# A change to a kernel

A Trainium2 kernel in Tile. Each change is traced through the code before it is run; then its result is given, and at the end why.

## The inputs

From the reference program:

~~~python
D_MODEL = 2048
BATCH = 1
SEQ = 256
DEPTH = 2
N_A_LAYERS = DEPTH // 2
N_B_LAYERS = DEPTH - N_A_LAYERS
SSM_GROUP = 16
SSM_GROUPS = D_MODEL // SSM_GROUP
SSM_STATE = 64
SCAN_CHUNK = 128
HEAD_DIM = 128
N_HEADS = D_MODEL // HEAD_DIM
DILATION_CFG = ((128, 1), (512, 4), (2048, 16))
N_GROUPS = len(DILATION_CFG)
ATTN_BLOCK = 128
D_FF = -(-8 * D_MODEL // (3 * 256)) * 256
EPS = 1e-6
kernel_name = 'yoco_s5_dilated_window_hybrid'
_drawn_inputs = setup_inputs
def setup_inputs(seed: int = 0) -> dict:
    key = jax.random.key(seed)
    ks = jax.random.split(key, 24)
    f32 = jnp.float32
    d = D_MODEL
    qkv_w = N_HEADS * HEAD_DIM
    nrm = lambda k, shape, scale: jax.random.normal(k, shape, f32) * scale
    n_idx = jnp.arange(SSM_STATE, dtype=f32)
    x = jax.random.normal(ks[0], (BATCH, SEQ, d), f32)
    mix_norm = 1.0 + nrm(ks[1], (DEPTH, d), 0.02)
    ffn_norm = 1.0 + nrm(ks[2], (DEPTH, d), 0.02)
    ssm_a_re = -0.5 + nrm(ks[3], (N_A_LAYERS, SSM_GROUPS, SSM_STATE), 0.01)
    ssm_a_im = math.pi * n_idx + nrm(ks[4], (N_A_LAYERS, SSM_GROUPS, SSM_STATE), 0.01)
    ssm_log_dt = jax.random.uniform(ks[5], (N_A_LAYERS, SSM_GROUPS), f32, math.log(1e-3), math.log(1e-1))
    ssm_b_re = nrm(ks[6], (N_A_LAYERS, SSM_GROUPS, SSM_STATE, SSM_GROUP), SSM_GROUP ** -0.5)
    ssm_b_im = nrm(ks[7], (N_A_LAYERS, SSM_GROUPS, SSM_STATE, SSM_GROUP), SSM_GROUP ** -0.5)
    ssm_c_re = nrm(ks[8], (N_A_LAYERS, SSM_GROUPS, SSM_GROUP, SSM_STATE), SSM_STATE ** -0.5)
    ssm_c_im = nrm(ks[9], (N_A_LAYERS, SSM_GROUPS, SSM_GROUP, SSM_STATE), SSM_STATE ** -0.5)
    ssm_d = nrm(ks[10], (N_A_LAYERS, d), 1.0)
    w_glu = nrm(ks[11], (N_A_LAYERS, d, 2 * d), d ** -0.5)
    kv_norm = 1.0 + nrm(ks[12], (d,), 0.02)
    w_kv = nrm(ks[13], (d, 2 * qkv_w), d ** -0.5)
    k_norm = 1.0 + nrm(ks[14], (HEAD_DIM,), 0.02)
    w_q = nrm(ks[15], (N_B_LAYERS, d, N_GROUPS * qkv_w), d ** -0.5)
    q_norm = 1.0 + nrm(ks[16], (N_B_LAYERS, N_GROUPS, HEAD_DIM), 0.02)
    w_o = nrm(ks[17], (N_B_LAYERS, qkv_w, d), qkv_w ** -0.5)
    w_gate_up = nrm(ks[18], (DEPTH, d, 2 * D_FF), d ** -0.5)
    w_down = nrm(ks[19], (DEPTH, D_FF, d), D_FF ** -0.5)
    return {'x': x, 'mix_norm': mix_norm, 'ffn_norm': ffn_norm,
            'ssm_a_re': ssm_a_re, 'ssm_a_im': ssm_a_im, 'ssm_log_dt': ssm_log_dt,
            'ssm_b_re': ssm_b_re, 'ssm_b_im': ssm_b_im, 'ssm_c_re': ssm_c_re, 'ssm_c_im': ssm_c_im,
            'ssm_d': ssm_d, 'w_glu': w_glu, 'kv_norm': kv_norm, 'w_kv': w_kv, 'k_norm': k_norm,
            'w_q': w_q, 'q_norm': q_norm, 'w_o': w_o, 'w_gate_up': w_gate_up, 'w_down': w_down}
def setup_inputs(seed=0):
    import zlib
    import numpy as np
    out = dict(_drawn_inputs(seed))
    spreads = {}
    factors = {'mix_norm': 5.224,
     'ffn_norm': 2.847,
     'ssm_a_re': 8.0,
     'kv_norm': 6.842,
     'k_norm': 8.0,
     'q_norm': 8.0}
    for name, (base, spread) in spreads.items():
        noise = np.random.default_rng([zlib.crc32(name.encode()), seed]).standard_normal(out[name].shape)
        drawn = base * np.exp(spread * noise) if base else spread * noise
        out[name] = jnp.asarray(drawn.astype(out[name].dtype))
    for name, factor in factors.items():
        out[name] = (out[name] * factor).astype(out[name].dtype)
    return out
~~~

## The kernel

This version passes the check below. Parts that the changes do not touch are left out, as marked.

~~~python
import itertools
import math
from contextlib import ExitStack
import numpy as np
import concourse.bacc as bacc
import concourse.bass as bass
import concourse.tile as tile
from concourse import bass_utils, mybir
from concourse._compat import with_exitstack
FP32 = mybir.dt.float32
F32R = mybir.dt.float32r
I32 = mybir.dt.int32
AF = mybir.ActivationFunctionType
ALU = mybir.AluOpType
AX = mybir.AxisListType
PSUM = bass.MemoryType.PSUM
P = 128
D = 2048
SEQ = 256
KT = 16
DFF = 5632
NF = DFF // 512
NH = 16
HD = 128
NG = 3
NR = 4
CL = 32
GI = 16
NS = 64
EPS = 1e-6
SM_SCALE = float(HD) ** -0.5
BIG = 1e30
MAGIC = 12582912.0
# ... lines 34 to 39 left out
SIN_C = [-1.66666666e-01, 8.33333133e-03, -1.98408945e-04, 2.75266386e-06, -2.39095852e-08]
COS_C = [-4.99999995e-01, 4.16666407e-02, -1.38884035e-03, 2.47618853e-05, -2.60770891e-07]
EXP_C = [1.0 / math.factorial(k) for k in range(8)]
NW = 8
WARM = 3
LEAD = 4
HALF1 = (0, 5, 1, 6, 2, 7, 4)
BSTEPS = (2, 2, 3)
class InOrder:
    def __init__(self, tc, engine):
        self.tc, self.engine = tc, engine
    def __getattr__(self, name):
        call = getattr(self.engine, name)
        return lambda *a, **k: self.tc.keep_in_program_order(call(*a, **k))
class Net:
    def __init__(self, ctx, tc, io):
        self.ctx, self.tc, self.nc, self.io = ctx, tc, tc.nc, io
        nc = self.nc
        self.const = ctx.enter_context(tc.tile_pool(name="const", bufs=1))
        self.xres = ctx.enter_context(tc.tile_pool(name="xres", bufs=2))
        self.act = ctx.enter_context(tc.tile_pool(name="act", bufs=6))
        self.ps_mm = ctx.enter_context(tc.tile_pool(name="ps_mm", bufs=4, space=PSUM))
        self.ps_tr = ctx.enter_context(tc.tile_pool(name="ps_tr", bufs=2, space=PSUM))
        self.ps_ms = ctx.enter_context(tc.tile_pool(name="ps_ms", bufs=2, space=PSUM))
        self.ident = self.const.tile([P, P], FP32, name="ident")
        self.mhalf = self.const.tile([P, 8], FP32, name="mhalf")
        nc.gpsimd.memset(self.mhalf, -0.5)
        self.now, self.todo = 0, {}
    def alloc_x(self):
        t = [self.xres.tile([P, 4, 512], FP32, name="xr", tag="xr") for _ in range(2)]
        self.x = [[t[th][:, nb] for nb in range(4)] for th in range(2)]
    def act_tile(self):
        return self.act.tile([P, 8, 2, SEQ], F32R, name="actt", tag="actt")
    def act_raw(self, shape):
        return self.act.tile(shape, FP32, name="actr", tag="actt")
    def open_weights(self):
        tc = self.tc
        self.wraw = self.ctx.enter_context(tc.tile_pool(name="wraw", bufs=3, side="right", reuse_waits="tile"))
        self.wsp = self.ctx.enter_context(tc.tile_pool(name="wsp", bufs=3, side="right", reuse_waits="tile"))
    def load_chunk(self, src, queue=None):
        raw = self.wraw.tile([P, 4, 512], FP32, name="raw")
        (queue or self.nc.sync).dma_start(out=raw, in_=src)
        return raw
    def split(self, raw, half, scalar=None, vector=None):
        r = raw[:, 2 * half:2 * half + 2]
        hi = self.wsp.tile([P, 2, 512], F32R, name="whi")
        lo = self.wsp.tile([P, 2, 512], F32R, name="wlo")
        (scalar or self.nc.scalar).copy(out=hi, in_=r)
        (vector or self.nc.vector).tensor_tensor(out=lo, in0=r, in1=hi.bitcast(FP32), op=ALU.subtract)
        return [(hi[:, k], lo[:, k]) for k in range(2)]
    def warm(self, n, src, tensor):
        ps = self.ps_tr.tile([P, P], FP32, name="tr")
        for _ in range(n):
            tensor.matmul(ps, lhsT=src, rhs=src, start=True, stop=True)
    def open_block(self, n, k0=0, ps=None):
        return [ps or [self.ps_mm.tile([P, 512], FP32, name="mm") for _ in range(2)], k0, n, k0]
    def products(self, blk, ws, lhs, tensor=None):
        ps, k, n, k0 = blk
        matmul = (tensor or self.nc.tensor).matmul
        for hi, lo in ws:
            a = lhs[k]
            for th in range(2):
                ts = slice(th * P, (th + 1) * P)
                matmul(ps[th], lhsT=a[:, 0, ts], rhs=hi, start=(k == k0), stop=False)
                matmul(ps[th], lhsT=a[:, 0, ts], rhs=lo, start=False, stop=False)
                matmul(ps[th], lhsT=a[:, 1, ts], rhs=hi, start=False, stop=(k == n - 1))
            k += 1
        blk[1] = k
    def feed(self, blk, src, lhs):
        raw = self.load_chunk(src)
        for ws in [self.split(raw, half) for half in range(2)]:
            self.products(blk, ws, lhs)
            for f in self.todo.pop(self.now, ()):
                f()
            self.now += 1
    def defer(self, n, f):
        self.todo.setdefault(self.now + n, []).append(f)
    def flush(self):
        for t in sorted(self.todo):
            for f in self.todo.pop(t):
                f()
    def block(self, srcs, lhs):
        blk = self.open_block(4 * len(srcs))
        for src in srcs:
            self.feed(blk, src, lhs)
        return blk[0]
    def residual(self, nb, ps, dst=None):
        nc = self.nc
        for th in range(2):
            nc.vector.tensor_tensor(out=(self.x[th][nb] if dst is None else dst[th]),
                                    in0=self.x[th][nb], in1=ps[th], op=ALU.add)
    def stats_begin(self):
        self.ss = [self.const.tile([P, 4], FP32, name=f"ss{th}", tag=f"ss{th}", bufs=2) for th in range(2)]
    def stats(self, work, nb):
        nc = self.nc
        for th in range(2):
            junk = work.tile([P, 512], FP32, name="junk")
            nc.scalar.activation(out=junk, in_=self.x[th][nb], func=AF.Square,
                                 accum_out=self.ss[th][:, nb:nb + 1])
    def stats_end(self):
        nc = self.nc
        rs = []
        for th in range(2):
            m = self.const.tile([P, 1], FP32, name=f"m{th}", tag=f"m{th}", bufs=2)
            r = self.const.tile([P, 1], FP32, name=f"r{th}", tag=f"r{th}", bufs=2)
            nc.vector.tensor_reduce(out=m, in_=self.ss[th], axis=AX.X, op=ALU.add)
            nc.vector.tensor_scalar(out=m, in0=m, scalar1=1.0 / D, scalar2=EPS, op0=ALU.mult, op1=ALU.add)
            nc.gpsimd.tensor_tensor(out=r, in0=m, in1=self.mhalf[:, 0:1], op=ALU.pow)
            rs.append(r)
        return rs
    def xT_part(self, nb, sets):
        nc = self.nc
        for kp in range(2):
            ps = self.ps_tr.tile([P, 2, SEQ], FP32, name="tr")
# ... lines 154 to 165 left out
    def new_lhs(self):
        t = [self.act_tile() for _ in range(2)]
        return [t[k // 8][:, k % 8] for k in range(KT)]
    def gain_tile(self, name):
        t = self.const.tile([P, KT], FP32, name=name)
        self.nc.sync.dma_start(out=t, in_=self.io[name])
        return t
    def s5_glu(self):
        tc, nc, io = self.tc, self.nc, self.io
        carry = tc.alloc_tile_pool(name="s5carry", bufs=1)
        late = tc.alloc_tile_pool(name="s5late", bufs=1)
        early = tc.alloc_tile_pool(name="s5early", bufs=1, side="right")
        V = nc.vector
        T, A, G, W, S = (InOrder(tc, e) for e in (nc.tensor, nc.scalar, nc.gpsimd, nc.vector, nc.sync))
        xc = self.act_raw([P, 32, 2, 4, GI])
        spp = early.tile([P, 3, 64], FP32, name="spp")
        nc.sync.dma_start(out=spp, in_=io["sp"])
        for q in range(2):
            nc.sync.dma_start(out=xc[:, 16 * q:16 * q + 16], in_=io["x_c"][:, 16 * q:16 * q + 16])
        ds = late.tile([P, 2, 64], FP32, name="ds")
        dmask = late.tile([P, GI], FP32, name="dmask")
        A.dma_start(out=ds, in_=io["dsk"])
        A.dma_start(out=dmask, in_=io["dmask"])
        junk = early.tile([P, 1], FP32, name="junk1")
        A.activation(out=junk, in_=self.mhalf[:, 0:1], func=AF.Square)
        pairs = early.tile([P, P], FP32, name="pairs")
        nc.sync.dma_start(out=pairs, in_=io["pairs"])
        bt = early.tile([P, 2, 64, GI], FP32, name="bt")
        gb = early.tile([P, 64, GI], FP32, name="gb")
        nc.sync.dma_start(out=gb, in_=io["gain_b"])
        for q in range(2):
            nc.sync.dma_start(out=bt[:, :, 32 * q:32 * q + 32], in_=io["b"][:, :, 32 * q:32 * q + 32])
        masks = late.tile([P, 2], FP32, name="masks")
        nc.sync.dma_start(out=masks, in_=io["masks"])
        nc.sync.dma_start(out=self.ident, in_=io["ident"])
        ct = self.xres.tile([P, 2, 64, GI], FP32, name="ct", tag="xr")
        nc.sync.dma_start(out=ct, in_=io["c"])
        zero = late.tile([P, 4 * 16 * GI], FP32, name="fpr")
        def tl(nm, n=64, dt=FP32, tag=None):
            return early.tile([P, n], dt, name=nm, **({"tag": tag} if tag else {}))
        def ts(out, i, s1, s2, o0, o1=None):
            if o1 is None:
                V.tensor_scalar(out=out, in0=i, scalar1=s1, scalar2=None, op0=o0)
            else:
                V.tensor_scalar(out=out, in0=i, scalar1=s1, scalar2=s2, op0=o0, op1=o1)
        def stt(out, i, s, j, o0, o1):
            V.scalar_tensor_tensor(out=out, in0=i, scalar=s, in1=j, op0=o0, op1=o1)
        def tt(out, i, j, o, eng=None):
            (eng or V).tensor_tensor(out=out, in0=i, in1=j, op=o)
        def run(*its):
            its = list(its)
            while its:
                for it in list(its):
                    op = next(it, None)
                    if op is None:
                        its.remove(it)
                    else:
                        op()
        def exp(out, x, nm):
            t, n, e = tl(nm + "t", tag="et"), tl(nm + "n", tag="en"), tl(nm + "e", 64, I32, "ee")
            ts(x, x, -87.0, 88.0, ALU.max, ALU.min)
            ts(t, x, LOG2E, MAGIC, ALU.mult, ALU.add)
            ts(n, t, -MAGIC, None, ALU.add)
            stt(x, n, -LN2_HI, x, ALU.mult, ALU.add)
            stt(x, n, -LN2_LO, x, ALU.mult, ALU.add)
            ts(e, n, float(2 ** 23), float(127 * 2 ** 23), ALU.mult, ALU.add)
            ts(t, x, EXP_C[7], None, ALU.mult)
            for k in range(6, 0, -1):
                stt(t, t, EXP_C[k], x, ALU.add, ALU.mult)
            stt(out, t, 1.0, e.bitcast(FP32), ALU.add, ALU.mult)
# ... lines 236 to 245 left out
        dsm = late.tile([P, GI, 64], FP32, name="dsm")
        def d_skip():
            for o in range(GI):
                yield lambda: A.activation(out=dsm[:, o], in_=ds[:, 0], func=AF.Copy, scale=dmask[:, o:o + 1])
        tt(ds[:, 0], ds[:, 0], ds[:, 1], ALU.mult, G)
        skips = d_skip()
        run(itertools.islice(skips, 13))
        ssc = early.tile([P, 2, 4], FP32, name="ssc")
        for q in range(2):
            for s in range(4):
                junk = early.tile([P, 32, GI], FP32, name="xjunk", tag="gt", bufs=3)
                A.activation(out=junk, in_=xc[:, 16 * q:16 * q + 16, :, s].rearrange("p j x i -> p (j x) i"),
                             func=AF.Square, accum_out=ssc[:, q, s:s + 1])
        ps = self.ps_ms.tile([P, 4], FP32, name="ms")
        for q in range(2):
            T.matmul(ps, lhsT=pairs, rhs=ssc[:, q], start=(q == 0), stop=(q == 1))
        rc = early.tile([P, 4], FP32, name="rc")
        self.warm(NW, pairs, T)
        A.activation(out=rc, in_=ps, func=AF.Copy, scale=1.0 / D, bias=EPS)
        G.tensor_tensor(out=rc, in0=rc, in1=self.mhalf[:, 0:4], op=ALU.pow)
        run(skips)
        lr, dt, mag = tl("lr"), tl("dt"), tl("mag")
        li = spp[:, 1]
        ldt = tl("ldt")
        V.tensor_copy(out=ldt, in_=spp[:, 2])
        exp(dt, ldt, "e1")
        ang, q, sn, cs = tl("ang"), tl("q"), tl("sn"), tl("cs")
        tt(ang, li, dt, ALU.mult)
        ts(q, ang, 1.0 / (2.0 * math.pi), MAGIC, ALU.mult, ALU.add)
        ts(q, q, -MAGIC, None, ALU.add)
        stt(ang, q, -TWO_PI_1, ang, ALU.mult, ALU.add)
        stt(ang, q, -TWO_PI_2, ang, ALU.mult, ALU.add)
        stt(ang, q, -TWO_PI_3, ang, ALU.mult, ALU.add)
        ts(ang, ang, 0.5, None, ALU.mult)
        tt(q, ang, ang, ALU.mult)
        for dst, cc in ((sn, SIN_C), (cs, COS_C)):
            ts(dst, q, cc[4], None, ALU.mult)
            for k in range(3, -1, -1):
                stt(dst, dst, cc[k], q, ALU.add, ALU.mult)
        stt(sn, sn, 1.0, ang, ALU.add, ALU.mult)
        ts(cs, cs, 1.0, None, ALU.add)
        xr = tl("xr")
        ts(lr, spp[:, 0], -1e-4, None, ALU.min)
        tt(xr, lr, dt, ALU.mult)
        exp(mag, xr, "e2")
        pz = late.tile([P, 4, 3, 64], FP32, name="pz")
        tab = self.ps_mm.tile([P, 2, 3, 64], FP32, name="mm")
        ga = [self.ps_mm.tile([P, 512], FP32, name="mm")]
        bp, bq = [self.ps_mm.tile([P, 512], FP32, name="mm") for _ in range(2)]
        ga.append(bq)
        ga = [t.rearrange("p (k m i) -> p k m i", k=2, i=GI) for t in ga]
        tab3 = bp[:, 256:448].rearrange("p (z m) -> p z m", z=3)
        tabs = [tab[:, 0], tab[:, 1], tab3]
        lam = pz[:, 0, 1:3]
        t1, t2 = tl("t1"), tl("t2")
        den, ca, cb_ = tl("den"), tl("ca"), tl("cb_")
        tt(den, lr, lr, ALU.mult)
        tt(t2, li, li, ALU.mult)
        tt(den, den, t2, ALU.add)
        V.reciprocal(out=den, in_=den)
        tt(ca, lr, den, ALU.mult)
        tt(cb_, li, den, ALU.mult)
        t3, t4 = tl("t3"), tl("t4")
        stt(t1, sn, 2.0, cs, ALU.mult, ALU.mult)
        tt(lam[:, 1], t1, mag, ALU.mult)
        stt(t3, sn, -2.0, sn, ALU.mult, ALU.mult)
        stt(lam[:, 0], t3, 1.0, mag, ALU.add, ALU.mult)
        stt(pz[:, 0, 0], t1, -1.0, mag, ALU.mult, ALU.mult)
        A.copy(out=tabs[0], in_=pz[:, 0])
        gpb = [early.tile([P, 2, 16, GI], FP32, name=f"gpb{k}") for k in range(2)]
        gqt = late.tile([P, 2, 2, 16, GI], FP32, name="gq", tag="gm", bufs=2)
        cut = lambda t, a: t[:, a:a + 128].rearrange("p (q k r m) -> p q k r m", q=2, k=2, r=2)
        fp, prq, fq, prp = cut(bp, 0), cut(bq, 0), cut(bq, 128), cut(bp, 128)
        fsc = [fp[:, 0], fq[:, 0], fp[:, 1], fq[:, 1]]
        prs = [prq[:, 0], prp[:, 0], prq[:, 1], prp[:, 1]]
        def power(t):
            pr = [bq[:, 0:128].rearrange("p (k m) -> p k m", k=2), early.tile([P, 2, 64], FP32, name="pr")]
            out, last = tabs[t] if t < 3 else pz[:, 3], pz[:, 0] if t == 1 else tabs[t - 1]
            for r in range(2):
                tt(pr[r], pz[:, 0, 1 - r:3 - r], last[:, 1 + r].unsqueeze(1).broadcast_to([P, 2, 64]), ALU.mult, W)
            tt(out[:, 1:3], pr[0], pr[1], ALU.add, W)
            W.scalar_tensor_tensor(out=out[:, 0], in0=pr[0][:, 1], scalar=-1.0, in1=pr[1][:, 1],
                                   op0=ALU.mult, op1=ALU.subtract)
        def table(out, par):
            src = pz[:, 3].rearrange("p z (q e m) -> p z q e m", q=2, e=2)
            for r in range(2):
                W.tensor_copy(out=out[:, :, :, r].rearrange("p q k m -> p k q m"), in_=src[:, 1 - r:3 - r, :, par])
        cf = late.tile([P, 3, 64], FP32, name="cform")
        def coefs():
            ni = lam[:, 1]
            stt(t1, lam[:, 0], -1.0, ca, ALU.add, ALU.mult)
            tt(t2, ni, cb_, ALU.mult)
            stt(t3, lam[:, 0], -1.0, cb_, ALU.add, ALU.mult)
            tt(t4, ni, ca, ALU.mult)
            tt(cf[:, 0], t1, t2, ALU.add)
            tt(cf[:, 1], t3, t4, ALU.subtract)
            ts(cf[:, 2], cf[:, 0], -1.0, None, ALU.mult)
        gps = [early.tile([P, 2, 16, 4, GI], FP32, name=f"gp{qr}") for qr in range(4)]
        def gain(qr, eng):
            mo = 16 * qr
            tt(gps[qr][:, :, :, 3], bt[:, :, mo:mo + 16],
               gb[:, mo:mo + 16].unsqueeze(1).broadcast_to([P, 2, 16, GI]), ALU.mult, eng)
        def scale_x(j0, n):
            for s in range(4):
                v = xc[:, j0:j0 + n, :, s].rearrange("p j x i -> p (j x) i")
                yield lambda: A.activation(out=v, in_=v, func=AF.Copy, scale=rc[:, s:s + 1])
        def scale_g(j0, n):
            v = xc[:, j0:j0 + n].rearrange("p j x s i -> p (j x) s i")
            tt(v, v, rc.unsqueeze(1).unsqueeze(3).broadcast_to([P, 2 * n, 4, GI]), ALU.mult, G)
        def u_T(h, g, pss, ys=(0, 1)):
            for j in range(8):
                for y in ys:
                    src = xc[64 * y:64 * y + 64, 16 * h + 8 * g + j].rearrange("p x s i -> p (x s i)")
                    T.transpose(out=pss[y][:, j], in_=src,
                                identity=self.ident[64 * y:64 * y + 64, 64 * y:64 * y + 64])
        def u_out(h, g, pss, ys=(0, 1)):
            for y in ys:
                for xx in range(2):
                    yield lambda: A.activation(out=ub[h][:, 8 * g:8 * g + 8, y, xx], in_=pss[y], func=AF.Copy,
                                               scale=masks[:, xx:xx + 1])
        def taps(qr, two=True):
            mo = 16 * qr
            g = gps[qr]
            def mul(s, r):
                pr = (ga, gpb)[r][s % 2 if two else 0]
                tt(pr, tabs[2 - s][:, 1 - r:3 - r, mo:mo + 16].unsqueeze(3).broadcast_to([P, 2, 16, GI]),
                   g[:, r, :, 3].unsqueeze(1).broadcast_to([P, 2, 16, GI]), ALU.mult, W)
            def add(s):
                b = s % 2 if two else 0
                tt(g[:, :, :, s], ga[b], gpb[b], ALU.add, W)
            seq = "m20 m21 m10 a2 m11 m00 a1 m01 a0" if two else "m20 m21 a2 m10 m11 a1 m00 m01 a0"
            for w in seq.split():
                if w[0] == "m":
                    yield lambda: mul(int(w[1]), int(w[2]))
                else:
                    yield lambda: add(int(w[1]))
        def taps_g(qr):
            mo = 16 * qr
            g = gps[qr]
            for s in range(2, -1, -1):
                for r in range(2):
                    tt(gqt[:, r], pz[:, 2 - s, 1 - r:3 - r, mo:mo + 16].unsqueeze(3).broadcast_to([P, 2, 16, GI]),
                       g[:, r, :, 3].unsqueeze(1).broadcast_to([P, 2, 16, GI]), ALU.mult, G)
                tt(g[:, :, :, s], gqt[:, 0], gqt[:, 1], ALU.add, G)
        def taps_T(i, warm=0):
            g, j2 = gps[i // 4], i % 4
            gtt = early.tile([P, 2, 2, P], FP32, name="gt", tag="gt", bufs=3)
            ps = self.ps_tr.tile([P, 2, 2, P], FP32, name="tr")
            for _ in range(warm):
                T.matmul(ps[:, 0, 0], lhsT=pairs, rhs=pairs, start=True, stop=True)
            for j in range(2):
                for ri in range(2):
                    T.transpose(out=ps[:, j, ri],
                                in_=g[:, ri, 4 * j2 + 2 * j:4 * j2 + 2 * j + 2].rearrange("p x s i -> p (x s i)"),
                                identity=self.ident)
            A.copy(out=gtt, in_=ps)
            return gtt
        def inject(i, gtt):
            qr, j2 = divmod(i, 4)
            st = sts[qr // 2][:, qr % 2]
            ps = self.ps_ms.tile([P, 2, 4, NS], FP32, name="ms")
            for j in range(2):
                ju = (qr % 2) * 8 + 2 * j2 + j
                for ri in range(2):
                    for y in range(2):
                        T.matmul(ps[64 * y:64 * y + 64, ri, 2 * j:2 * j + 2],
                                 lhsT=gtt[:, j, ri, 64 * y:64 * y + 64],
                                 rhs=ub[qr // 2][:, ju, y].rearrange("p x c -> p (x c)"),
                                 start=True, stop=True)
            A.copy(out=st[:, 1:64, :, 4 * j2:4 * j2 + 4], in_=ps[:, :, :, 0:63].rearrange("p r m c -> p c r m"))
        cp = carry.tile([P, 2, 64, GI], FP32, name="cp")
        def pair(out, f, src):
            pr = late.tile([P, 2, 2, 16, GI], FP32, name="fpr")
            for k in range(2):
                tt(pr[:, k], f[k].unsqueeze(3).broadcast_to([P, 2, 16, GI]), src, ALU.mult, G)
            tt(out, pr[:, :, 0], pr[:, :, 1], ALU.add, G)
        def build_c(qr):
            mo = 16 * qr
            pair(cp[:, :, mo:mo + 16], [cf[:, k:k + 2, mo:mo + 16] for k in range(2)], ct[:, :, mo:mo + 16])
        cbs = {}
        def m_operand(qr):
            for j4 in range(2):
                m0 = 16 * qr + 8 * j4
                cbs[qr, j4] = cb = early.tile([P, 2, 8, 2, GI], FP32, name="cb", tag="cb", bufs=2)
                for y in range(2):
                    yield lambda: A.activation(out=cb[:, :, :, y], in_=cp[:, :, m0:m0 + 8], func=AF.Copy,
                                               scale=masks[:, y:y + 1])
        def build_m(qr):
            ps = self.ps_ms.tile([P, GI, 16], FP32, name="ms")
            def col(j):
                for ri in range(2):
                    for xx in range(2):
                        T.matmul(ps[64 * xx:64 * xx + 64, :, 2 * j:2 * j + 2].rearrange("p o y -> p y o"),
                                 lhsT=gps[qr][:, ri, 2 * j + xx].rearrange("p s i -> p (s i)"),
                                 rhs=cbs[qr, j // 4][:, ri, 2 * (j % 4) + xx],
                                 start=(j == 0 and ri == 0), stop=False, skip_group_check=True)
            def out():
                T.matmul(ps, lhsT=self.ident, rhs=dsm[:, :, 16 * qr:16 * qr + 16], start=False, stop=True,
                         skip_group_check=True)
                A.copy(out=mt[:, 3, qr], in_=ps.rearrange("p o m -> p m o"))
                if qr % 2:
                    for t in range(3):
                        n = 16 * (t + 1)
                        for xx in range(2):
                            (S, A if qr == 3 else S)[xx].dma_start(
                                out=mt[64 * xx:64 * xx + n, t, qr - 1:qr + 1],
                                in_=mt[64 * xx + 64 - n:64 * xx + 64, 3, qr - 1:qr + 1])
# ... lines 453 to 475 left out
        def steps(n, *its):
            run(*[itertools.islice(it, 2 * n) for it in its])
        fds = {}
        def powers(qr):
            mo = 16 * qr
            for t in range(4):
                pair(fds[qr][:, t], [pz[:, t, 1 - k:3 - k, mo:mo + 16] for k in range(2)], cp[:, :, mo:mo + 16])
        def y_tiles(pool, nm):
            return [pool.tile([P, 8, 4, GI], FP32, name=nm) for _ in range(2)]
        def y_local(qr):
            pss = yl[qr]
            def col(jq):
                for y in range(2):
                    for xx in range(2):
                        T.matmul(pss[y][64 * xx:64 * xx + 64, jq],
                                 lhsT=ub[qr // 2][:, (qr % 2) * 8 + jq, y, xx],
                                 rhs=mt[:, :, qr, 2 * jq + y],
                                 start=(jq == 0), stop=False, skip_group_check=True)
            for jq in range(8):
                yield lambda: col(jq)
        def y_state(qr, c0, c1):
            st, pss = states[qr // 2], yl[qr]
            def col(jq):
                for ri in range(2):
                    for xx in range(2):
                        for y in range(2):
                            r = slice(64 * y, 64 * y + 64)
                            T.matmul(pss[y][64 * xx + c0:64 * xx + c1, jq],
                                     lhsT=st[r, qr % 2, c0:c1, ri, 2 * jq + xx],
                                     rhs=fds[qr][r, :, ri, 2 * jq + xx],
                                     start=(qr > 1 and jq == 0 and ri == 0), stop=(ri == 1), skip_group_check=True)
            for jq in range(8):
                yield lambda: col(jq)
        def gelu(pss, local=None):
            if local is not None:
                for y in range(2):
                    tt(local[:, y], pss[y], local[:, y], ALU.add, W)
                pss = [local[:, y] for y in range(2)]
            gm = late.tile([P, 2, 4, 4, 2, GI], FP32, name="gm", tag="gm", bufs=2)
            for j4 in range(2):
                for y in range(2):
                    A.activation(out=gm[:, j4, :, :, y].rearrange("p t j o -> p j t o"),
                                 in_=pss[y][:, 4 * j4:4 * j4 + 4], func=AF.Gelu_apprx_tanh)
            return gm
        for t in range(1, 4):
            power(t)
        gain(0, G)
        scale_g(16, 8)
        for qr in (1, 2, 3):
            gain(qr, G)
        run(scale_x(0, 16))
        A.copy(out=pz[:, 1], in_=tabs[1])
        A.copy(out=pz[:, 2], in_=tabs[2])
        for g in range(2):
            pss = y_tiles(*((self.ps_tr, "tr") if g == 0 else (self.ps_ms, "ms")))
            pss = [t.rearrange("p j t o -> p j (t o)") for t in pss]
            u_T(0, g, pss)
            run(u_out(0, g, pss))
        run(taps(0))
        run(taps(1))
        coefs()
        taps_g(3)
        build_c(0)
        for qr in (1, 2, 3):
            build_c(qr)
        sq = [scan(qr) for qr in range(4)]
        gtt = taps_T(0, WARM)
        xs = scale_x(24, 8)
        for i in range(4):
            g0, gtt = gtt, taps_T(i + 1)
            inject(i, g0)
            if i in (1, 2):
                ps = self.ps_ms.tile([P, 8, 4 * GI], FP32, name="ms")
                u_T(1, 0, {i - 1: ps}, (i - 1,))
                run(u_out(1, 0, {i - 1: ps}, (i - 1,)))
            if i == 3:
                run(itertools.islice(xs, 1))
# ... lines 553 to 557 left out
        yl = {1: y_tiles(self.ps_mm, "mm")}
        pss = [t.rearrange("p j t o -> p j (t o)") for t in yl[1]]
        outs, cops = u_out(1, 1, pss), m_operand(0)
        for i in range(4, 12):
# ... lines 562 to 567 left out
            elif i > 7:
                run(itertools.islice(outs if i < 10 else cops, 2))
        fds = {0: self.xres.tile([P, 4, 2, 16, GI], FP32, name="fdx", tag="xr")}
        powers(0)
        fds[1] = self.xres.tile([P, 4, 2, 16, GI], FP32, name="fdx", tag="xr")
        powers(1)
        states = [self.act_raw([P, 2, NS, 2, 16])]
        def make_m(qr):
            it = build_m(qr)
            for j4 in range(2):
                run(itertools.islice(it, 4))
                if qr < 3:
                    nxt = nxt if j4 else m_operand(qr + 1)
                    run(itertools.islice(nxt, 2))
            run(it)
        make_m(0)
        for i in range(12, 16):
            g0 = gtt
            gtt = taps_T(i + 1) if i < 15 else None
            inject(i, g0)
            if i == 12:
                make_m(1)
            if i == 14:
                make_m(2)
                run(y_local(1))
                states.append(self.act_raw([P, 2, NS, 2, 16]))
        make_m(3)
        run(*[itertools.islice(it, 65) for it in sq[0:2]])
        early.release()
        self.open_weights()
        aheads = tc.alloc_tile_pool(name="s5ahead", bufs=1, side="right")
        slots = [(b, c, h) for b in HALF1 for c in range(2) for h in range(2)]
        raws, ws, lhs = {}, {}, []
        def load(k, queue):
            b, c, _ = slots[k]
            raws[b, c] = self.load_chunk(io["w_glu"][b, c], queue)
        def high(k):
            b, c, h = slots[k]
            if (b, c) not in raws:
                load(k, S)
            r = raws[b, c][:, 2 * h:2 * h + 2]
            hi = self.wsp.tile([P, 2, 512], F32R, name="whi")
            lo = self.wsp.tile([P, 2, 512], F32R, name="wlo")
            A.copy(out=hi, in_=r)
            ws[k] = (r, hi, lo)
        warm = late.tile([P, 1], FP32, name="warm")
        A.activation(out=warm, in_=masks[:, 0:1], func=AF.Gelu_apprx_tanh)
        load(0, S)
        yl[0] = y_tiles(self.ps_tr, "tr")
        run(y_local(0))
        run(y_state(0, 0, 32))
        ahead = {}
        for qr in (2, 3):
            yl[qr] = y_tiles(self.ps_ms, "ms")
            run(y_local(qr))
            ahead[qr] = aheads.tile([P, 2, 8, 4, GI], FP32, name=f"ahead{qr}")
            for y in range(2):
                A.copy(out=ahead[qr][:, y], in_=yl[qr][y])
        high(0)
        high(1)
        run(sq[0], itertools.islice(sq[1], 52))
        def rest(k):
            r, hi, lo = ws[k]
            tt(lo, r, hi.bitcast(FP32), ALU.subtract, W)
        gtile = {}
        by_class = lambda v: v.rearrange("p (b t c) -> p b t c", b=2, t=4)
        by_half = lambda pt, xx: pt[:, :, xx].rearrange("p t (b c) -> p b t c", b=2)
        def turn(qr, j4):
            if qr % 2 == 0 and j4 == 0:
                gtile[qr // 2] = self.act_tile()
                lhs.extend(gtile[qr // 2][:, k] for k in range(8))
            pt = self.ps_ms.tile([P, 4, 2, NS], FP32, name="ms")
            for t in range(4):
                T.transpose(out=pt[:, t], in_=gms[qr][:, j4, t].rearrange("p j y o -> p (j y o)"),
                            identity=self.ident)
            for xx in range(2):
                A.copy(out=by_class(lhs[4 * qr + 2 * j4 + xx][:, 0]), in_=by_half(pt, xx))
            return pt
        def low(qr, j4, pt):
            for xx in range(2):
                a = lhs[4 * qr + 2 * j4 + xx]
                tt(by_class(a[:, 1]), by_half(pt, xx), by_class(a[:, 0]).bitcast(FP32), ALU.subtract, W)
        banks = [[t.rearrange("p a b c -> p (a b c)") for t in yl[qr]] for qr in range(2)]
        last = len(HALF1) - 1
# ... lines 652 to 674 left out
        for qr in (2, 3):
# ... lines 676 to 713 left out
                yl[3] = y_tiles(self.ps_mm, "mm")
# ... lines 715 to 722 left out
        with tc.tile_pool(name="glu", bufs=2, reuse_waits="tile") as work:
# ... lines 724 to 739 left out
            for nb in range(4):
                ps = whole(4 + nb)
                sg = []
                for th in range(2):
                    s = work.tile([P, 512], FP32, name="sg", bufs=4)
# ... lines 745 to 757 left out
    def ffn(self, layer, lhs, rs, nxt=None, out=None):
        nc, io = self.nc, self.io
        with self.tc.tile_pool(name=f"ffn{layer}", bufs=2, reuse_waits="tile") as work:
            rr = None
            for phase, fbs in enumerate((range(0, 6), range(6, NF))):
                hts = {}
                for f in fbs:
                    sg, hh = [], []
                    ps = self.block([io["w_gu"][layer, f, c] for c in range(4)], lhs)
                    for th in range(2):
                        s = work.tile([P, 512], FP32, name="sg", bufs=4)
# ... lines 769 to 777 left out
                    for kp in range(2):
                        pt = self.ps_tr.tile([P, 2, SEQ], FP32, name="tr")
# ... lines 780 to 794 left out
                for nb in range(4):
                    ps = self.block([io["w_down"][layer, nb, f] for f in fbs], hts)
                    if last and out is not None:
                        for th in range(2):
                            o = work.tile([P, 512], FP32, name="o")
# ... lines 800 to 808 left out
    def attention(self, kvl, ql, rs, gain):
        nc, io, tc = self.nc, self.io, self.tc
        work = tc.alloc_tile_pool(name="attn", bufs=2, reuse_waits="tile")
        dms = [work.tile([P, 3 * P * (th + 1) // 2], FP32, name=f"dm{th}", bufs=1) for th in range(2)]
        hg = work.tile([P, 4], FP32, name="hg", bufs=1)
# ... lines 814 to 817 left out
        for th in range(2):
            t = work.tile([P, 1], FP32, name=f"r2{th}", bufs=1)
            nc.vector.tensor_scalar(out=t, in0=rs[th], scalar1=rs[th], scalar2=1.0 / HD, op0=ALU.mult, op1=ALU.mult)
            r2.append(t)
        def head_stats(ps):
            ssq = work.tile([P, 2, 4], FP32, name="ssq")
            sc = work.tile([P, 2, 4], FP32, name="sc")
            for th in range(2):
                sq = work.tile([P, 4, HD], FP32, name="sq", bufs=1)
                nc.scalar.activation(out=sq, in_=ps[th].rearrange("p (h e) -> p h e", h=4), func=AF.Square)
                nc.vector.tensor_reduce(out=ssq[:, th], in_=sq, axis=AX.X, op=ALU.add)
                nc.vector.tensor_scalar(out=ssq[:, th], in0=ssq[:, th], scalar1=r2[th], scalar2=EPS,
                                        op0=ALU.mult, op1=ALU.add)
            nc.gpsimd.tensor_tensor(out=sc, in0=ssq, in1=self.mhalf.rearrange("p (a b) -> p a b", a=2), op=ALU.pow)
            return sc
        def head_apply(ps, sc):
            ns = []
            for th in range(2):
                nc.vector.tensor_scalar(out=sc[:, th], in0=sc[:, th], scalar1=rs[th], scalar2=None, op0=ALU.mult)
                qs = work.tile([P, 4, HD], FP32, name="qs", bufs=2)
                nc.vector.tensor_tensor(out=qs, in0=ps[th].rearrange("p (h e) -> p h e", h=4),
                                        in1=sc[:, th].unsqueeze(2).broadcast_to([P, 4, HD]), op=ALU.mult)
                ns.append(qs)
            return ns
        def head_norm(ps):
            return head_apply(ps, head_stats(ps))
        def heads_T(ns, hp):
            pt = self.ps_tr.tile([P, 2, SEQ], FP32, name="tr")
            for hh in range(2):
                for th in range(2):
                    nc.tensor.transpose(out=pt[:, hh, th * P:(th + 1) * P], in_=ns[th][:, 2 * hp + hh],
                                        identity=self.ident)
            return pt
        kT = self.act_raw([P, NH, SEQ])
        vv = self.act_raw([P, 2, D])
        def k_T(ns, nb, hp):
            pt = heads_T(ns, hp)
            h = 4 * nb + 2 * hp
            nc.scalar.activation(out=kT[:, h:h + 2], in_=pt, func=AF.Copy, scale=hg[:, 3:4])
# ... lines 857 to 868 left out
        def q_T(ns, b, hp):
            pt = heads_T(ns, hp)
            if hp == 0:
                qT[b] = work.tile([P, 4, SEQ], FP32, name="qT", bufs=4)
            for k in range(2):
                u = 2 * hp + k
                g = (4 * b + u) % NG
                nc.scalar.activation(out=qT[b][:, u], in_=pt[:, k], func=AF.Copy, scale=hg[:, g:g + 1])
        def scores(h, th):
# ... lines 878 to 882 left out
            sc = work.tile([P, n + 2 * m], FP32, name=f"s{th}", bufs=1)
            dm = dms[th]
            pool, nm = ((self.ps_tr, "tr"), (self.ps_ms, "ms"))[th]
            ps = pool.tile([P, n + 2 * m], FP32, name=nm)
# ... lines 887 to 898 left out
            mx = work.tile([P, 1], FP32, name="mx")
            nc.vector.tensor_reduce(out=mx, in_=sc, axis=AX.X, op=ALU.max)
            nc.vector.tensor_scalar(out=mx, in0=mx, scalar1=-SM_SCALE, scalar2=None, op0=ALU.mult)
            z = work.tile([P, 1], FP32, name="z")
            nc.scalar.activation(out=sc, in_=sc, func=AF.Exp, scale=SM_SCALE, bias=mx, accum_out=z)
            nc.vector.reciprocal(out=z, in_=z)
            pr = work.tile([P, n], FP32, name=f"p{th}", bufs=2)
# ... lines 906 to 913 left out
        def p_T(h):
            pp = [pps.pop((h, th)) for th in range(2)]
            pt = self.ps_tr.tile([P, 3, P], FP32, name="tr")
            nc.tensor.transpose(out=pt[:, 0], in_=pp[0], identity=self.ident)
            nc.tensor.transpose(out=pt[:, 1], in_=pp[1][:, 0:P], identity=self.ident)
            nc.tensor.transpose(out=pt[:, 2], in_=pp[1][:, P:SEQ], identity=self.ident)
            pTs[h] = work.tile([P, 3, P], FP32, name="pT", bufs=1)
            nc.scalar.copy(out=pTs[h], in_=pt)
        def values(h):
            pT = pTs.pop(h)
            po = self.ps_ms.tile([P, SEQ], FP32, name="ms")
            nc.tensor.matmul(po, lhsT=vv[:, 0, h * HD:(h + 1) * HD], rhs=pT[:, 0:2].rearrange("p a b -> p (a b)"),
                             start=True, stop=False)
            nc.tensor.matmul(po[:, P:SEQ], lhsT=vv[:, 1, h * HD:(h + 1) * HD], rhs=pT[:, 2],
                             start=False, stop=True)
            a = oT[h]
            nc.scalar.copy(out=a[:, 0], in_=po)
            nc.vector.tensor_tensor(out=a[:, 1], in0=po, in1=a[:, 0].bitcast(FP32), op=ALU.subtract)
        NQ = NG * 4
# ... lines 933 to 955 left out
        for nb in range(4):
# ... lines 957 to 962 left out
            for th in range(2):
                junk = work.tile([P, 512], FP32, name="sq", tag="sq", bufs=1)
# ... lines 965 to 971 left out
def yoco_kernel(ctx: ExitStack, tc: tile.TileContext, io: dict):
    net = Net(ctx, tc, io)
    (l0,), rs, gains = net.s5_glu()
    (kvl, ql), rs = net.ffn(0, l0, rs, nxt=[gains["g_kv"], gains["g_mix1"]])
    l1, rs = net.attention(kvl, ql, rs, gains["g_ffn1"])
    net.ffn(1, l1, rs, out=io["out"])
def _chunks(w):
    k, n = w.shape
    return np.ascontiguousarray(w.reshape(k // 512, 4, P, n // 512, 512).transpose(3, 0, 2, 1, 4))
def _tokens():
    return np.arange(SEQ).reshape(2, CL, NR).transpose(0, 2, 1).reshape(SEQ)
def _layouts(x, mix_norm, ffn_norm, ssm_a_re, ssm_a_im, ssm_log_dt, ssm_b_re, ssm_b_im, ssm_c_re, ssm_c_im,
             ssm_d, w_glu, kv_norm, w_kv, k_norm, w_q, q_norm, w_o, w_gate_up, w_down):
    f = np.float32
    ca = np.ascontiguousarray
    def gmaj(a):
        r = a.reshape((32, 2, 2) + a.shape[1:])
        return r
    def pstate(a):
        return gmaj(a).transpose(1, 3, 0, 2).reshape(P, 64)
    ldt = np.broadcast_to(ssm_log_dt[0][:, None], (128, NS))
    sp = np.stack([pstate(ssm_a_re[0]), pstate(ssm_a_im[0]), pstate(ldt)], axis=1)
    def pb(a):
        return gmaj(a).transpose(1, 3, 0, 2, 4).reshape(P, 64, GI)
    b = np.stack([pb(ssm_b_re[0]), pb(ssm_b_im[0])], axis=1)
    cT = [ssm_c_re[0].transpose(0, 2, 1), ssm_c_im[0].transpose(0, 2, 1)]
    c = np.stack([pb(t) for t in cT], axis=1)
    pairs = np.tile(np.eye(NS, dtype=f), (2, 2))
    gm = mix_norm[0].reshape(32, 2, 2, GI)
    gain_b = np.broadcast_to(gm.transpose(1, 0, 2, 3)[:, None], (2, NS, 32, 2, GI)).reshape(P, 64, GI)
    def xrow(a):
        r = a.reshape(32, 2, 2, GI).transpose(2, 3, 0, 1).reshape(2, 1, GI, 64)
        return np.broadcast_to(r, (2, 4, GI, 64)).reshape(P, 64)
    dsk = np.stack([xrow(ssm_d[0]), xrow(mix_norm[0])], axis=1)
    dmask = np.zeros((2, 4, GI, GI), f)
    dmask[:, 3] = np.eye(GI, dtype=f)
    dmask = dmask.reshape(P, GI)
    rows = np.arange(P)
    masks = np.stack([rows < 64, rows >= 64], axis=1).astype(f)
    x2 = x.reshape(SEQ, D)
    wg = w_glu[0].reshape(8, 4, 2, 2, GI, 2 * D).transpose(0, 3, 1, 2, 4, 5).reshape(D, 2 * D)
    tok = _tokens()
    dd = tok[:, None] - tok[None, :]
    oks = [(dd >= 0) & (dd <= 128), (dd >= 0) & (dd % 4 == 0), (dd >= 0) & (dd % 16 == 0)]
    full = [np.where(o, dd, BIG).astype(f) for o in oks]
    dist = []
    for th in range(2):
        rows = [d[th * P:(th + 1) * P, 0:(th + 1) * P] for d in full]
        own = [np.concatenate([d[CL * r:CL * r + CL].reshape(CL, th + 1, NR, CL)[:, :, r] for r in range(NR)])
               for d in rows[1:]]
        dist.append(np.concatenate([rows[0]] + [d.reshape(P, -1) for d in own], axis=1))
    def gv(v):
        return ca(v.reshape(KT, P).T)
    return {
        "ident": np.eye(P, dtype=f),
        "sp": sp, "b": b, "c": c, "pairs": pairs, "gain_b": gain_b, "dsk": dsk, "dmask": dmask, "masks": masks,
        "x_c": x2.reshape(NS, 4, 2, 16, 2, 2, GI).transpose(4, 0, 2, 3, 5, 1, 6).reshape(P, 32, 2, 4, GI), "x_t": x2[tok].reshape(2, P, D),
        "g_ffn0": gv(ffn_norm[0]), "g_ffn1": gv(ffn_norm[1]), "g_mix1": gv(mix_norm[1]), "g_kv": gv(kv_norm),
        "headg": np.concatenate([q_norm[0], k_norm[None]], axis=0).T,
        "dist0": dist[0], "dist1": dist[1],
        "w_glu": _chunks(wg), "w_kv": _chunks(w_kv), "w_q": _chunks(w_q[0].reshape(D, NG, NH, HD).transpose(0, 2, 1, 3).reshape(D, NG * NH * HD)), "w_o": _chunks(w_o[0]),
        "w_gu": np.stack([_chunks(w_gate_up[i]) for i in range(2)]),
        "w_down": np.stack([_chunks(w_down[i]) for i in range(2)]),
    }
def kernel(**inputs):
    arrays = {k: np.ascontiguousarray(v) for k, v in _layouts(**{k: np.asarray(v) for k, v in inputs.items()}).items()}
    nc = bacc.Bacc("TRN2", target_bir_lowering=False, num_devices=1)
    io = {k: nc.dram_tensor(k, v.shape, FP32, kind="ExternalInput").ap() for k, v in arrays.items()}
    out = nc.dram_tensor("out", (2, P, D), FP32, kind="ExternalOutput")
    io["out"] = out.ap()
    with tile.TileContext(nc) as tc:
        yoco_kernel(tc, io)
    res = bass_utils.run_bass_kernel_spmd(nc, [arrays], core_ids=[0])
    out = np.empty((SEQ, D), np.float32)
    out[_tokens()] = res.results[0]["out"].reshape(SEQ, D)
    return out.reshape(1, SEQ, D)
~~~

## The check

Each version is built for the chip and then run in the instruction-level simulator with its race detector on. The run must end, and the outputs must be finite and agree with the reference within bounds. A version can fail by a data race, a semaphore race, a deadlock, NaN or inf, wrong values, a read of memory that it has not written, or a refusal by the build. The simulator fills memory that was never written with NaN and refuses most reads of bytes that still belong to an earlier tile. Tile gives a tile its slot at its first write; tiles of one tag take their slots in the order in which the code first writes them, while other ready work may be reordered; a deadlock over slots is found when the kernel is built.

## Change 1, to the kernel above

~~~diff
--- before.py
+++ after.py
@@ -178,14 +178,12 @@
         V = nc.vector
         T, A, G, W, S = (InOrder(tc, e) for e in (nc.tensor, nc.scalar, nc.gpsimd, nc.vector, nc.sync))
         xc = self.act_raw([P, 32, 2, 4, GI])
-        spp = early.tile([P, 3, 64], FP32, name="spp")
-        nc.sync.dma_start(out=spp, in_=io["sp"])
+        sp = late.tile([P, 5 * 64 + GI + 2], FP32, name="sp")
+        nc.sync.dma_start(out=sp, in_=io["sp"])
+        spp, ds = [sp[:, a:b].rearrange("p (k m) -> p k m", m=64) for a, b in ((0, 192), (192, 320))]
+        dmask, masks = sp[:, 320:320 + GI], sp[:, 320 + GI:]
         for q in range(2):
             nc.sync.dma_start(out=xc[:, 16 * q:16 * q + 16], in_=io["x_c"][:, 16 * q:16 * q + 16])
-        ds = late.tile([P, 2, 64], FP32, name="ds")
-        dmask = late.tile([P, GI], FP32, name="dmask")
-        A.dma_start(out=ds, in_=io["dsk"])
-        A.dma_start(out=dmask, in_=io["dmask"])
         junk = early.tile([P, 1], FP32, name="junk1")
         A.activation(out=junk, in_=self.mhalf[:, 0:1], func=AF.Square)
         pairs = early.tile([P, P], FP32, name="pairs")
@@ -195,8 +193,6 @@
         nc.sync.dma_start(out=gb, in_=io["gain_b"])
         for q in range(2):
             nc.sync.dma_start(out=bt[:, :, 32 * q:32 * q + 32], in_=io["b"][:, :, 32 * q:32 * q + 32])
-        masks = late.tile([P, 2], FP32, name="masks")
-        nc.sync.dma_start(out=masks, in_=io["masks"])
         nc.sync.dma_start(out=self.ident, in_=io["ident"])
         ct = self.xres.tile([P, 2, 64, GI], FP32, name="ct", tag="xr")
         nc.sync.dma_start(out=ct, in_=io["c"])
@@ -263,7 +259,6 @@
         self.warm(NW, pairs, T)
         A.activation(out=rc, in_=ps, func=AF.Copy, scale=1.0 / D, bias=EPS)
         G.tensor_tensor(out=rc, in0=rc, in1=self.mhalf[:, 0:4], op=ALU.pow)
-        run(skips)
         lr, dt, mag = tl("lr"), tl("dt"), tl("mag")
         li = spp[:, 1]
         ldt = tl("ldt")
@@ -312,6 +307,7 @@
         stt(lam[:, 0], t3, 1.0, mag, ALU.add, ALU.mult)
         stt(pz[:, 0, 0], t1, -1.0, mag, ALU.mult, ALU.mult)
         A.copy(out=tabs[0], in_=pz[:, 0])
+        run(skips)
         gpb = [early.tile([P, 2, 16, GI], FP32, name=f"gpb{k}") for k in range(2)]
         gqt = late.tile([P, 2, 2, 16, GI], FP32, name="gq", tag="gm", bufs=2)
         cut = lambda t, a: t[:, a:a + 128].rearrange("p (q k r m) -> p q k r m", q=2, k=2, r=2)
@@ -319,13 +315,16 @@
         fsc = [fp[:, 0], fq[:, 0], fp[:, 1], fq[:, 1]]
         prs = [prq[:, 0], prp[:, 0], prq[:, 1], prp[:, 1]]
         def power(t):
+            run(power_ops(t))
+        def power_ops(t):
             pr = [bq[:, 0:128].rearrange("p (k m) -> p k m", k=2), early.tile([P, 2, 64], FP32, name="pr")]
             out, last = tabs[t] if t < 3 else pz[:, 3], pz[:, 0] if t == 1 else tabs[t - 1]
             for r in range(2):
-                tt(pr[r], pz[:, 0, 1 - r:3 - r], last[:, 1 + r].unsqueeze(1).broadcast_to([P, 2, 64]), ALU.mult, W)
-            tt(out[:, 1:3], pr[0], pr[1], ALU.add, W)
-            W.scalar_tensor_tensor(out=out[:, 0], in0=pr[0][:, 1], scalar=-1.0, in1=pr[1][:, 1],
-                                   op0=ALU.mult, op1=ALU.subtract)
+                yield lambda: tt(pr[r], pz[:, 0, 1 - r:3 - r], last[:, 1 + r].unsqueeze(1).broadcast_to([P, 2, 64]),
+                                 ALU.mult, W)
+            yield lambda: tt(out[:, 1:3], pr[0], pr[1], ALU.add, W)
+            yield lambda: W.scalar_tensor_tensor(out=out[:, 0], in0=pr[0][:, 1], scalar=-1.0, in1=pr[1][:, 1],
+                                                 op0=ALU.mult, op1=ALU.subtract)
         def table(out, par):
             src = pz[:, 3].rearrange("p z (q e m) -> p z q e m", q=2, e=2)
             for r in range(2):
@@ -333,13 +332,16 @@
         cf = late.tile([P, 3, 64], FP32, name="cform")
         def coefs():
             ni = lam[:, 1]
-            stt(t1, lam[:, 0], -1.0, ca, ALU.add, ALU.mult)
-            tt(t2, ni, cb_, ALU.mult)
-            stt(t3, lam[:, 0], -1.0, cb_, ALU.add, ALU.mult)
-            tt(t4, ni, ca, ALU.mult)
-            tt(cf[:, 0], t1, t2, ALU.add)
-            tt(cf[:, 1], t3, t4, ALU.subtract)
-            ts(cf[:, 2], cf[:, 0], -1.0, None, ALU.mult)
+            wstt = lambda out, j: W.scalar_tensor_tensor(out=out, in0=lam[:, 0], scalar=-1.0, in1=j,
+                                                         op0=ALU.add, op1=ALU.mult)
+            yield lambda: wstt(t1, ca)
+            yield lambda: tt(t2, ni, cb_, ALU.mult, W)
+            yield lambda: wstt(t3, cb_)
+            yield lambda: tt(t4, ni, ca, ALU.mult, W)
+            yield lambda: tt(cf[:, 0], t1, t2, ALU.add, W)
+            yield lambda: tt(cf[:, 1], t3, t4, ALU.subtract, W)
+            yield lambda: W.scalar_tensor_tensor(out=cf[:, 2], in0=t1, scalar=-1.0, in1=t2,
+                                                 op0=ALU.mult, op1=ALU.subtract)
         gps = [early.tile([P, 2, 16, 4, GI], FP32, name=f"gp{qr}") for qr in range(4)]
         def gain(qr, eng):
             mo = 16 * qr
@@ -517,23 +519,24 @@
                     A.activation(out=gm[:, j4, :, :, y].rearrange("p t j o -> p j t o"),
                                  in_=pss[y][:, 4 * j4:4 * j4 + 4], func=AF.Gelu_apprx_tanh)
             return gm
-        for t in range(1, 4):
+        for t in range(1, 3):
             power(t)
         gain(0, G)
         scale_g(16, 8)
         for qr in (1, 2, 3):
             gain(qr, G)
-        run(scale_x(0, 16))
+        xs = scale_x(0, 16)
+        run(itertools.islice(xs, 2))
         A.copy(out=pz[:, 1], in_=tabs[1])
         A.copy(out=pz[:, 2], in_=tabs[2])
+        run(xs)
         for g in range(2):
             pss = y_tiles(*((self.ps_tr, "tr") if g == 0 else (self.ps_ms, "ms")))
             pss = [t.rearrange("p j t o -> p j (t o)") for t in pss]
             u_T(0, g, pss)
             run(u_out(0, g, pss))
-        run(taps(0))
-        run(taps(1))
-        coefs()
+        run(taps(0), power_ops(3))
+        run(taps(1), coefs())
         taps_g(3)
         build_c(0)
         for qr in (1, 2, 3):
@@ -581,17 +584,17 @@
                     run(itertools.islice(nxt, 2))
             run(it)
         make_m(0)
+        make_m(1)
         for i in range(12, 16):
             g0 = gtt
             gtt = taps_T(i + 1) if i < 15 else None
             inject(i, g0)
-            if i == 12:
-                make_m(1)
-            if i == 14:
+            if i == 13:
                 make_m(2)
                 run(y_local(1))
                 states.append(self.act_raw([P, 2, NS, 2, 16]))
-        make_m(3)
+            if i == 14:
+                make_m(3)
         run(*[itertools.islice(it, 65) for it in sq[0:2]])
         early.release()
         self.open_weights()
@@ -615,7 +618,6 @@
         load(0, S)
         yl[0] = y_tiles(self.ps_tr, "tr")
         run(y_local(0))
-        run(y_state(0, 0, 32))
         ahead = {}
         for qr in (2, 3):
             yl[qr] = y_tiles(self.ps_ms, "ms")
@@ -623,6 +625,8 @@
             ahead[qr] = aheads.tile([P, 2, 8, 4, GI], FP32, name=f"ahead{qr}")
             for y in range(2):
                 A.copy(out=ahead[qr][:, y], in_=yl[qr][y])
+            if qr == 2:
+                run(y_state(0, 0, 32))
         high(0)
         high(1)
         run(sq[0], itertools.islice(sq[1], 52))
@@ -1008,6 +1012,7 @@
     dmask = dmask.reshape(P, GI)
     rows = np.arange(P)
     masks = np.stack([rows < 64, rows >= 64], axis=1).astype(f)
+    sp = np.concatenate([sp.reshape(P, -1), dsk.reshape(P, -1), dmask, masks], axis=1)
     x2 = x.reshape(SEQ, D)
     wg = w_glu[0].reshape(8, 4, 2, 2, GI, 2 * D).transpose(0, 3, 1, 2, 4, 5).reshape(D, 2 * D)
     tok = _tokens()
@@ -1024,7 +1029,7 @@
         return ca(v.reshape(KT, P).T)
     return {
         "ident": np.eye(P, dtype=f),
-        "sp": sp, "b": b, "c": c, "pairs": pairs, "gain_b": gain_b, "dsk": dsk, "dmask": dmask, "masks": masks,
+        "sp": sp, "b": b, "c": c, "pairs": pairs, "gain_b": gain_b,
         "x_c": x2.reshape(NS, 4, 2, 16, 2, 2, GI).transpose(4, 0, 2, 3, 5, 1, 6).reshape(P, 32, 2, 4, GI), "x_t": x2[tok].reshape(2, P, D),
         "g_ffn0": gv(ffn_norm[0]), "g_ffn1": gv(ffn_norm[1]), "g_mix1": gv(mix_norm[1]), "g_kv": gv(kv_norm),
         "headg": np.concatenate([q_norm[0], k_norm[None]], axis=0).T,
~~~

### Trace

1. The hunks, in order.
   - Loads: `spp`, `ds`, `dmask` and `masks` become slices of one late tile `sp`, [P, 338], filled by one DMA.
   - `run(skips)` moves after `A.copy(out=tabs[0], ...)`. It touches `dsm`.
   - `power` becomes a generator `power_ops`, using `pr[0]` in PSUM `bq[:, 0:128]` and an SBUF tile `pr`.
   - `coefs` becomes a generator on W, and `cf[:, 2]` comes from `t1`, `t2`.
   - The main sequence has powers 1 and 2 up front, `xs` in two parts, `run(taps(0), power_ops(3))` and `run(taps(1), coefs())`.
   - `make_m(1)`, `make_m(2)`, `y_local(1)`, the second `states` tile and `make_m(3)` move.
   - `y_state(0, 0, 32)` moves behind the copies of `ahead[2]`.
   - Host: the concatenated `sp`; `dsk`, `dmask` and `masks` leave the dict.

2. Does the packed load match its slices? Host widths are 3·64 = 192, 2·64 = 128, 16 and 2, in that order, giving 338. The slices are 0:192, 192:320, 320:336 and 336:338. `masks[:, xx:xx + 1]` remains a [P, 1] fp32 SBUF operand. In bytes, `sp` takes 1352 per partition, against 768 + 512 + 64 + 8 = 1352 before. About 768 of them move from early to late, which is small. The layout closes.

3. Does the delay of the last three skips starve a reader? `dsm` is first read by `build_m`'s identity matmul, far below the new `run(skips)`. Thirteen columns are written earlier, and columns 13 to 15 here, before that matmul. `ds` and `dmask` keep their data. No fault.

4. Do the lambdas of `power_ops` bind a stale `r`? `run` does `op = next(it, None)` and calls `op()` before that generator is advanced, so `r` is 0 on the first call and 1 on the second. `mul(int(w[1]), int(w[2]))` is likewise called while `w` is current. Late binding is harmless here.

5. `power(1)` and `power(2)` run alone. `power(1)` reads `pz[:, 0]` and writes `tabs[1]`; `power(2)` writes `tabs[2]`, which is `bp[:, 256:448]`, away from `bq[:, 0:128]`. The copies to `pz[:, 1]` and `pz[:, 2]` follow both. These two are right.

6. Who else uses `bq` while `power_ops(3)` is open? The lines are `ga.append(bq)` and `ga = [t.rearrange("p (k m i) -> p k m i", k=2, i=GI) for t in ga]`, so `ga[1]` is all 512 columns of `bq`. `mul(s, r)` takes `pr = (ga, gpb)[r][s % 2 if two else 0]`. With `two=True`, a multiply with s = 1, r = 0 writes `ga[1]`. In `power_ops`, `pr[0]` is `bq[:, 0:128]`. The byte ranges overlap in full.

7. Does the alternation keep the product's life clear of that write? `run` takes one operation from each generator per round. The taps sequence is `m20 m21 m10 a2 m11 m00 a1 m01 a0`:
   - Round 1: `m20` writes `ga[0]`; power op 0 writes `pr[0]` = `bq[:, 0:128]`.
   - Round 2: `m21` writes `gpb[0]`; power op 1 writes the SBUF `pr[1]`.
   - Round 3: `m10` writes `ga[1]`, columns 0 to 511 of `bq`; power op 2 then does `out[:, 1:3] = pr[0] + pr[1]`, reading columns 0 to 127.
   - Round 4: `a2` reads `ga[0]`, `gpb[0]`; power op 3 reads `pr[0][:, 1]`, columns 64 to 127, for `out[:, 0]`.
   - Round 5: `m11` writes `gpb[1]`, and power has ended.

   The product of op 0 is lost in round 3, before either reader.

8. Could scheduling rescue it? All these go through W, an `InOrder` on the vector engine, and the tracked write-after-write and read-after-write dependencies preserve exactly this program order. So there is no race report and no unwritten byte: op 2 reads initialized taps data. `a1` still reads an intact `ga[1]`, since op 0 came before `m10`. Only `pz[:, 3]` is damaged, certainly and on every schedule.

9. What does the damaged value look like? The intended `pz[:, 3]` is the fourth power of lambda, magnitude at most 1. In its place, `pr[0]` holds `tabs[1]` real parts times `g[:, 0, :, 3]`, the first 128 of 512 products. The factor g is `bt` times `gb`: `b` has scale 16^-0.5 = 0.25 and `mix_norm` is about 5.224, so g has a spread near 1.3 with tails past 4. Real and imaginary slots of `pz[:, 3]` each get such a number plus a correct `pr[1]` below 1. Over 128 · 64 = 8192 entries many complex magnitudes exceed 2, and some probably exceed 4.

10. Where does it go? `table` copies `pz[:, 3]` into scan coefficients, and `powers` multiplies it into `fds[qr][:, 3]`. The body of `scan` is left out. The states are [P, 2, 64, 2, 16], with columns 1 to 63 injected four tokens apart, and the printed tables come from the fourth power; this indicates a recurrence over 63 columns. A multiplier of magnitude 2 gives about 9e18 after 63 steps. A multiplier of 4.1 reaches about 4e38, past fp32. Even before overflow in the state, a value above 1.8e19 overflows in the Square of `stats`. Opposite infinities in the state products or the matmul over partitions give NaN.

11. Does `coefs` alongside `taps(1)` repeat the overlap? It writes only SBUF `t1` to `t4` and `cf`; `lam` is `pz[:, 0, 1:3]`. `cf[:, 2] = -t1 - t2` equals the negated `cf[:, 0]`. `build_c(0)` comes after. This pairing is sound.

12. Moved products. `make_m(0)` has already issued `m_operand(1)` into `cbs`, so `make_m(1)` directly behind it has its operands; `make_m(2)` and `make_m(3)` keep their order. `y_local(1)` follows the mt copies of both qr = 0 and 1. `y_state(0, 0, 32)` still follows `y_local(0)`, whose first matmul has `start=True`, and nothing between them writes `yl[0]`. The slot of the second `states` tile depends partly on left-out lines; nothing printed shows a cycle.

13. Ranking: the loss of `pr[0]` in `bq` is certain on every schedule. No earlier build fault appears in the printed lines. The outcome lies between finite wrong values and overflow. With multipliers well above 1 fed into a 64-column recurrence, inf or NaN is the likelier first report; finite wrong values is the alternative, as the scan's lines are not printed.

Verdict before the run: it produces NaN or inf (chance of passing: 3 in 100).

### Result

The version produced NaN or inf.

~~~text
NonfiniteError: actr_107 has 1 nonfinite elements, 0.008138020833333332%
~~~

## Trying a fix

Step 7 found it: `m10` overwrites `pr[0]` in `bq`. The message's 1 nonfinite element (0.00814%, so of 12288) in `actr_107`, an `act_raw` tile, is likely a scan state grown by the damaged `pz[:, 3]`. `taps(0)` can avoid `ga[1]`; `two=False` does, keeping the interleaving.

~~~diff
--- before.py
+++ after.py
@@ -536,5 +536,5 @@
             u_T(0, g, pss)
             run(u_out(0, g, pss))
-        run(taps(0), power_ops(3))
+        run(taps(0, two=False), power_ops(3))
         run(taps(1), coefs())
         taps_g(3)
~~~

With `two=False`, `taps(0)` multiplies only into `ga[0]` and `gpb[0]`, and each add precedes the next overwrite. `bq[:, 0:128]` therefore keeps its product until power op 3 in round 4; `taps(1)` uses `ga[1]` only afterwards. No tile or byte is added. The remaining risk is a fault that the nonfinite state hid, in the moved `make_m` and `y_state` calls or in left-out lines; the printed orders look sound. Chance of passing: 85 in 100.

The patched version passed the check.

The run confirms that clearing `ga[1]` from `taps(0)` is enough in the simulator; the patched version was not run on a chip. That the named tile is a scan state remains a guess at left-out lines. The patch cures the fault. It gives up the alternating tap scratch of `taps(0)` and keeps the interleaving. Finishing `power_ops(3)` before `taps(0)` would mend it too, without that interleaving.

## Why change 1 failed

The rule comes from the code: a product in scratch must be read before another interleaved generator overwrites it. In the passing kernel the loop `for t in range(1, 4):` finished `power(3)` before `run(taps(0))`, so sharing `bq` was harmless. On a chip (not run) the same program order on the vector engine would also destroy the product.

The trace in hindsight. The forecast was right, and by the real cause. Steps 6 and 7 decided it, and both hold.

Step 10 rested on the left-out `scan` and guessed where overflow appears. The result settles step 13's doubt between finite and nonfinite, and likely points to the state itself; the exact operation is not shown. The patched version keeps the packed load, the moved `make_m` calls and `coefs`, and passes with them, which agrees with steps 2, 11 and 12.

To carry over. When sequential operations become generators run in alternation, list each scratch range with its aliases in both streams and check, round by round, that every value is read before the other stream writes those columns.
